# A change to a kernel

A Trainium2 kernel in Tile for eight cores. Each change is traced through the code before it is run; then its result is given, and at the end why.

## The inputs

From the reference program:

~~~python
D_MODEL = 1024
BATCH = 1
SEQ = 256
DEPTH = 1
HEAD_DIM = 64
H_SB = 6
H_MOBA = 5
H_DSA = 5
W_SB = H_SB * HEAD_DIM
W_MOBA = H_MOBA * HEAD_DIM
W_DSA = H_DSA * HEAD_DIM
MOBA_BLOCK = 256
MOBA_TOPK = 3
MOBA_Q_CHUNK = 64
DSA_TOPK_MAX = 256
IDX_HEADS = 8
IDX_DIM = 64
Q_BLOCK = 128
D_FF = -(-8 * D_MODEL // (3 * 256)) * 256
N_BRANCH = 3
D_IN = 3 * W_SB + 3 * W_MOBA + 3 * W_DSA + IDX_HEADS * IDX_DIM + IDX_DIM + IDX_HEADS + N_BRANCH * D_MODEL
RMS_EPS = 1e-6
NEG_BIG = -1e30
ALIBI_HEADS = H_MOBA + H_DSA
kernel_name = "hybrid_sb_moba_dsa_adaln_sandwich"
_drawn_inputs = setup_float32
def setup_float32(seed: int = 0) -> dict:
    key = jax.random.key(0)
    ks = jax.random.split(key, 16)
    nrm = lambda k, shape, s: jax.random.normal(k, shape, jnp.float32) * s
    L, D = DEPTH, D_MODEL
    return {
        "x": nrm(ks[0], (BATCH, SEQ, D), 1.0),
        "c": nrm(ks[1], (BATCH, D), 1.0),
        "w_ada": nrm(ks[2], (L, D, 6 * D), 0.5 * D ** -0.5),
        "b_ada": nrm(ks[3], (L, 6 * D), 0.01),
        "g_pre_mix": 1.0 + nrm(ks[4], (L, D), 0.02),
        "g_post_mix": 1.0 + nrm(ks[5], (L, D), 0.02),
        "w_in": nrm(ks[6], (L, D, D_IN), D ** -0.5),
        "b_gate": nrm(ks[7], (L, N_BRANCH * D), 0.01),
        "w_proj_sb": nrm(ks[8], (L, W_SB, D), W_SB ** -0.5),
        "w_proj_moba": nrm(ks[9], (L, W_MOBA, D), W_MOBA ** -0.5),
        "w_proj_dsa": nrm(ks[10], (L, W_DSA, D), W_DSA ** -0.5),
        "w_o": nrm(ks[11], (L, D, D), D ** -0.5),
        "g_pre_ffn": 1.0 + nrm(ks[12], (L, D), 0.02),
        "g_post_ffn": 1.0 + nrm(ks[13], (L, D), 0.02),
        "w_up": nrm(ks[14], (L, D, 2 * D_FF), D ** -0.5),
        "w_down": nrm(ks[15], (L, D_FF, D), D_FF ** -0.5),
    }
def setup_float32(seed=0):
    import zlib
    import numpy as np
    out = dict(_drawn_inputs(seed))
    spreads = {}
    factors = {'b_ada': 2.875,
     'g_pre_mix': 2.873,
     'g_post_mix': 8.0,
     'b_gate': 21.505,
     'g_pre_ffn': 22.579,
     'g_post_ffn': 33.176}
    for name, (base, spread) in spreads.items():
        noise = np.random.default_rng([zlib.crc32(name.encode()), seed]).standard_normal(out[name].shape)
        drawn = base * np.exp(spread * noise) if base else spread * noise
        out[name] = __import__('jax').numpy.asarray(drawn.astype(out[name].dtype))
    for name, factor in factors.items():
        out[name] = (out[name] * factor).astype(out[name].dtype)
    return out
def setup_inputs():
    return {k: jnp.asarray(v).astype(jnp.bfloat16) for k, v in setup_float32(0).items()}
~~~

## The kernel

This version passes the check below.

~~~python
import numpy as np
from concourse import mybir
import concourse.bass as bass
A = mybir.AluOpType
F = mybir.ActivationFunctionType
X = mybir.AxisListType.X
BF = mybir.dt.bfloat16
F32 = mybir.dt.float32
G8 = [list(range(8))]
ALL = ("core_a", "core_b", "hbm")
NEG = -1e30
def input_shard_spec():
    return {
        "c": (None, ALL),
        "w_ada": (None, ALL, None),
        "w_proj_sb": (None, None, ALL),
        "w_proj_moba": (None, None, ALL),
        "w_proj_dsa": (None, None, ALL),
        "w_o": (None, ALL, None),
        "w_down": (None, ALL, None),
    }
def _consts():
    import ml_dtypes
    bf = ml_dtypes.bfloat16
    q = np.arange(256)[:, None]
    k = np.arange(256)[None, :]
    strict = np.where(k < q, 0.0, 1.0)
    causal = np.where(k <= q, 0.0, 1.0)
    sl = (2.0 ** (-8.0 * np.arange(1, 11) / 10)).astype(np.float32)
    per = np.zeros(16, np.float32)
    per[6:11] = sl[0::2]
    per[11:16] = sl[1::2]
    al = np.zeros((3, 1280), np.float32)
    r = per.copy()
    for i in range(3):
        p = r.astype(bf).astype(np.float32)
        al[i, 512:1024] = np.repeat(p, 32)
        r = r - p
    al[:, 256:512] = np.arange(256, dtype=np.float32)[None]
    rep = NEG * np.tile(np.eye(32, dtype=np.float32), (1, 16))
    tie = np.tile((256.0 - np.arange(256, dtype=np.float32)) * 2.0 ** -110, (32, 1)).astype(np.float32)
    blocks = []
    for i in range(8):
        rows = slice(32 * i, 32 * i + 32)
        blocks += [np.concatenate([strict[rows], causal[rows], rep, tie], 1), al]
    return np.concatenate(blocks, 0).astype(np.float32).astype(bf)
def kernel(tc, ins, outs):
    with tc.manual_schedule():
        _body(tc, ins, outs)
def _body(tc, ins, outs):
    nc = tc.nc
    V, S, T, P = nc.vector, nc.scalar, nc.tensor, nc.gpsimd
    consts_d = nc.inline_tensor(_consts(), name="constsc")
    w_in = ins["w_in"][0]
    SYNC = mybir.DependencyInfo(mybir.DependencyClass.Sync, mybir.DependencyReason.DATA)
    def after(inst, on):
        tc.add_manual_dep(inst.ins, on.ins.name, SYNC, reason="pace")
    with tc.sbuf_pool(name="sb", bufs=1) as sb, tc.psum_pool(name="ps", bufs=1) as psp:
        n = [0]
        def t(shape, dt=F32, name=None):
            n[0] += 1
            return sb.tile(shape, dt, name=name or f"t{n[0]}")
        B = [psp.tile([128, 512], F32, name=f"bank{i}") for i in range(8)]
        x = t([128, 2, 1024], BF, "x")
        cc_ = t([128, 1], BF, "cc_")
        wa = t([128, 2048], BF, "wa")
        xo = t([128, 2, 128], BF, "xo")
        wixk = t([128, 8, 72], BF, "wixk")
        wixq = t([128, 8, 512], BF, "wixq")
        prmA = t([56, 128], BF, "prmA")
        prmB = t([27, 128], BF, "prmB")
        cst = t([35, 1280], BF, "cst")
        mk = cst[0:32, 0:512].rearrange("p (a k) -> p a k", a=2)
        rep = cst[0:32, 512:1024]
        tie = cst[0:32, 1024:1280]
        ralib = cst[:, 512:1024]
        msel = t([35, 256], BF, "msel")
        wqkv = t([128, 8, 384], BF, "wqkv")
        wg = t([128, 8, 3, 128], BF, "wg")
        wp = t([128, 8, 128], BF, "wp")
        wo = t([128, 1024], BF, "wo")
        wa2 = t([128, 4096], BF, "wa2")
        wup = t([128, 8, 2, 352], BF, "wup")
        wd = t([128, 3, 1024], BF, "wd")
        wz = t([128, 512], BF, "wz")
        idf = t([128, 128], F32, "idf")
        idb = t([128, 128], BF, "idb")
        tri = t([128, 128], BF, "tri")
        negs = t([128, 128], BF, "negs")
        eps = t([128, 1], F32, "eps")
        G4 = t([128, 128], F32, "G4")
        repT = t([128, 32], F32, "repT")
        modp = t([128, 16], F32, "modp")
        modall = t([128, 8, 16], F32, "modall")
        modp2 = [t([128, 8 + 16 * i], F32, f"modp2{i}") for i in range(2)]
        modall2 = [t([128, 8, 8 + 16 * i], F32, f"modall2{i}") for i in range(2)]
        kixo = t([128, 32], F32, "kixo")
        kix = t([128, 8, 32], F32, "kix")
        ko = t([128, 256], BF, "ko")
        kall = t([128, 8, 256], BF, "kall")
        vo = t([128, 256], BF, "vo")
        vall = t([128, 8, 256], BF, "vall")
        qs = t([128, 8, 2, 32], BF, "qs")
        qall = t([128, 8, 64], BF, "qall")
        oT = [t([128, 4, 32], BF, f"oT{i}") for i in range(2)]
        oall = [t([128, 4, 8, 32], BF, f"oall{i}") for i in range(2)]
        yp = [t([128, 8, 16, 8], BF, f"yp{i}") for i in range(2)]
        yr = [t([128, 8, 128], BF, f"yr{i}") for i in range(2)]
        h2 = [t([128, 8, 16], BF, f"h2{i}") for i in range(2)]
        h2all = [t([128, 8, 128], BF, f"h2all{i}") for i in range(2)]
        zp = [t([128, 8, n_, 32], BF, f"zp{i}") for i, n_ in enumerate((4, 2, 2))]
        zr = [t([128, 8, 32 * n_], BF, f"zr{i}") for i, n_ in enumerate((4, 2, 2))]
        fo = t([128, 256], BF, "fo")
        foall = t([128, 8, 256], BF, "foall")
        def load(out, in_, on=None):
            d = nc.sync.dma_start(out=out, in_=in_)
            if on is not None:
                after(d, on)
            return d
        xsrc = ins["x"][0].rearrange("(t p) d -> p t d", p=128)
        wqix = w_in[:, 3072:3584].rearrange("(k p) n -> p k n", p=128)
        load(x[:, 0, :], xsrc[:, 0, :])
        S.preload_act_table_set("natural_log_exp_and_others")
        P.dma_start(out=cc_[:], in_=ins["c"][0].rearrange("(p o) -> p o", o=1))
        load(x[:, 1, :], xsrc[:, 1, :])
        P.dma_start(out=wa[:, 0:1024], in_=ins["w_ada"][0, :, 0:1024])
        pid = nc.sync.partition_id()
        load(wa[:, 1024:2048], ins["w_ada"][0, :, 1024:2048])
        load(prmA[0:48, :], ins["b_ada"][0].rearrange("(r p) -> r p", p=128))
        load(prmA[48:56, :], ins["g_pre_mix"][0].rearrange("(r p) -> r p", p=128))
        load(xo[:], ins["x"][0, bass.ds(pid * 32, 32), :].flatten().rearrange("(h p c) -> p h c", h=2, c=128))
        load(wixk[:], w_in[:, 3584:3656].rearrange("(k p) n -> p k n", p=128))
        load(wixq[:, 0:2, :], wqix[:, 0:2, :])
        def warm(k, b=7):
            for _ in range(k):
                T.matmul(B[b][:], wz[:, 0:128], wz[:], start=True, stop=True)
        with tc.collective(
            replica_groups=G8, sems=19,
            shared_outs=[modall[:], modall2[0][:], modall2[1][:], kix[:], kall[:], vall[:], qall[:], oall[0][:], oall[1][:], yr[0][:], yr[1][:], h2all[0][:], h2all[1][:], zr[0][:], zr[1][:], zr[2][:], foall[:]],
        ) as cc:
            ns = [0]
            def send(*pairs, **kw):
                i = ns[0]
                ns[0] += 1
                inc = 0
                for dst, src, kw in pairs:
                    inc += cc.remote_dma_broadcast_einops(dst, src, remote_sem=cc.sems[i], **kw)
                cc.wait_inc(cc.sems[i], inc, acquire=[p[0] for p in pairs])
            AG2 = dict(repeat="R p f -> S p R f")
            AG3 = dict(repeat="R p c f -> S p c R f")
            A2A = dict(rearrange="R p S f -> S p R f")
            V.memset(wz[:], 0.0)
            P.memset(eps[:], 1e-6)
            P.memset(idf[:], 1.0)
            P.affine_select(out=idf[:], in_=idf[:], pattern=[[1, 128]], compare_op=A.is_equal, fill=0.0, base=0, channel_multiplier=-1)
            P.tensor_copy(idb[:], idf[:])
            P.memset(G4[:], 1.0)
            g4 = G4[:].rearrange("p (g a) -> p g a", a=8)
            P.affine_select(out=g4, in_=g4, pattern=[[-8, 16], [0, 8]], compare_op=A.is_ge, fill=0.0, base=0, channel_multiplier=1)
            P.affine_select(out=g4, in_=g4, pattern=[[8, 16], [0, 8]], compare_op=A.is_ge, fill=0.0, base=7, channel_multiplier=-1)
            P.memset(negs[:], -1.0)
            P.affine_select(out=tri[:], in_=negs[:], pattern=[[-1, 128]], compare_op=A.is_ge, fill=0.0, base=0, channel_multiplier=1)
            P.memset(qs[:], 0.0)
            warm(9)
            e = t([128, 1])
            S.activation(e[:], cc_[:], F.Exp, scale=-1.0)
            ss = t([128, 2])
            sso = t([128, 2])
            sq = t([128, 1024])
            sq2 = t([128, 256])
            rst = t([128, 2])
            D = t([128, 2, 2, 128], BF, "D")
            prmT = t([128, 83], F32, "prmT")
            def rsqrt(out, in_):
                S.activation(out, in_, F.Ln, bias=eps[:])
                S.activation(out, out, F.Exp, scale=-0.5)
            S.activation(sq[:], x[:, 0, :], F.Square, scale=1.0 / 32, accum_out=ss[:, 0:1])
            rsqrt(rst[:, 0:1], ss[:, 0:1])
            S.activation(sq[:], x[:, 1, :], F.Square, scale=1.0 / 32, accum_out=ss[:, 1:2])
            V.tensor_scalar(out=e[:], in0=e[:], scalar1=1.0, scalar2=None, op0=A.add)
            V.reciprocal(e[:], e[:])
            ca = t([128, 1])
            V.tensor_tensor(out=ca[:], in0=e[:], in1=cc_[:], op=A.mult)
            chl = t([128, 2], BF)
            V.tensor_copy(chl[:, 0:1], ca[:])
            V.tensor_tensor(out=chl[:, 1:2], in0=ca[:], in1=chl[:, 0:1], op=A.subtract)
            pm = B[4]
            for j in range(16):
                T.matmul(pm[:, 2 * j:2 * j + 2], wa[:, 128 * j:128 * j + 128], chl[:], start=True, stop=True)
            V.tensor_scalar(out=D[:, 0, 0, :], in0=idb[:], scalar1=rst[:, 0:1], scalar2=None, op0=A.mult)
            modi = V.tensor_reduce(out=modp[:], in_=pm[:, 0:32].rearrange("p (j two) -> p j two", two=2), axis=X, op=A.add)
            send((modall[:], modp[:], AG2))
            rT = t([128, 32], F32, "rT")
            for h in range(2):
                V.scalar_tensor_tensor(out=sq2[:, 0:128], in0=xo[:, h, :], scalar=1.0 / 1024, in1=xo[:, h, :], op0=A.mult, op1=A.mult, accum_out=sso[:, h:h + 1])
            V.scalar_tensor_tensor(out=D[:, 0, 1, :], in0=idf[:], scalar=rst[:, 0:1], in1=D[:, 0, 0, :], op0=A.mult, op1=A.subtract)
            T.matmul(B[7][:, 0:56], prmA[:], idb[0:56, 0:56], start=True, stop=True)
            for h in range(2):
                T.matmul(B[6][:, 128 * h:128 * h + 128], xo[:, h, :], idb[:], start=True, stop=True)
            sst = t([128, 2], F32, "sst")
            def xt(tt, j0, j1):
                for j in range(j0, j1):
                    o = (j % 2) * 256 + tt * 128
                    for hl in range(2):
                        T.matmul(B[j // 2][:, o:o + 128], x[:, tt, 128 * j:128 * j + 128], D[:, tt, hl, :], start=(hl == 0), stop=(hl == 1))
            S.copy(prmT[:, 0:56], B[7][:, 0:56])
            for h in range(2):
                T.matmul(B[5][:, 16 * h:16 * h + 16], sso[:, h:h + 1].broadcast_to([128, 128]), g4[:, :, 0], start=True, stop=True)
            xt(0, 0, 8)
            rsqrt(rst[:, 1:2], ss[:, 1:2])
            rsqrt(rT[:], B[5][:, 0:32])
            T.matmul(B[5][:, 32:34], G4[:], sso[:], start=True, stop=True)
            S.activation(D[:, 1, 0, :], idf[:], F.Copy, scale=rst[:, 1:2])
            S.copy(sst[:], B[5][:, 32:34])
            load(wixq[:, 2:4, :], wqix[:, 2:4, :], modi)
            load(wixq[:, 4:8, :], wqix[:, 4:8, :])
            load(prmB[24:27, :], ins["b_gate"][0].rearrange("(b r) -> b r", b=3)[:, bass.ds(pid * 128, 128)])
            for i, nm in enumerate(["g_post_mix", "g_pre_ffn", "g_post_ffn"]):
                load(prmB[8 * i:8 * i + 8, :], ins[nm][0].rearrange("(r p) -> r p", p=128))
            load(cst[:], consts_d[bass.ds(pid * 35, 35), :])
            wada2 = ins["w_ada"][0, :, 2048:6144]
            load(wa2[:, 0:1024], wada2[:, 0:1024])
            warm(2, 4)
            m16 = t([128, 16], F32, "m16")
            xn = t([128, 8, 32], F32, "xn")
            V.tensor_reduce(out=m16[:], in_=modall[:].rearrange("p r f -> p f r"), axis=X, op=A.add)
            V.tensor_tensor(out=m16[:], in0=m16[:], in1=prmT[:, 0:16], op=A.add)
            a1 = t([128, 8], F32, "a1")
            V.scalar_tensor_tensor(out=a1[:], in0=m16[:, 8:16], scalar=1.0, in1=prmT[:, 48:56], op0=A.add, op1=A.mult)
            V.tensor_tensor(out=xn[:].rearrange("p k (h r) -> p h r k", h=2), in0=B[6][:, 0:256].rearrange("p (h r k) -> p h r k", h=2, k=8), in1=rT[:].rearrange("p (h r) -> p h r", h=2).unsqueeze(3).broadcast_to([128, 2, 16, 8]), op=A.mult)
            rhi = t([128, 1], BF)
            rlo = t([128, 1])
            P.tensor_copy(rhi[:], rst[:, 1:2])
            P.tensor_tensor(out=rlo[:], in0=rst[:, 1:2], in1=rhi[:], op=A.subtract)
            P.tensor_scalar(out=D[:, 1, 1, :], in0=idf[:], scalar1=rlo[:], scalar2=None, op0=A.mult)
            xt(1, 0, 8)
            warm(2)
            ho = t([128, 8, 32], F32, "ho")
            V.tensor_tensor(out=ho[:], in0=xn[:], in1=a1[:].unsqueeze(2).broadcast_to([128, 8, 32]), op=A.mult)
            V.tensor_tensor(out=ho[:], in0=ho[:], in1=m16[:, 0:8].unsqueeze(2).broadcast_to([128, 8, 32]), op=A.add)
            hown = t([128, 8, 2, 32], BF, "hown")
            V.tensor_copy(hown[:, :, 0, :], ho[:])
            V.tensor_tensor(out=hown[:, :, 1, :], in0=ho[:], in1=hown[:, :, 0, :], op=A.subtract)
            hT = t([128, 8, 256], BF, "hT")
            def hchunk(j, eng):
                src = B[j // 2][:, (j % 2) * 256:(j % 2) * 256 + 256]
                if eng is S:
                    return S.activation(hT[:, j, :], src, F.Identity, scale=a1[:, j:j + 1], bias=m16[:, j:j + 1])
                return V.tensor_scalar(out=hT[:, j, :], in0=src, scalar1=a1[:, j:j + 1], scalar2=m16[:, j:j + 1], op0=A.mult, op1=A.add)
            for j in range(6):
                hch = hchunk(j, S)
            hchunk(6, V)
            korder = range(8)
            for i, k in enumerate(korder):
                for d in range(2):
                    T.matmul(B[4][64 * d:64 * d + 64, 0:64], wixk[:, k, 0:64], hown[:, i, :, :].rearrange("p a b -> p (a b)"), start=(i == 0), stop=(i == 7), tile_position=(0, 64 * d))
            kixi = V.tensor_reduce(out=kixo[:], in_=B[4][:, 0:64].rearrange("p (a b) -> p b a", a=2), axis=X, op=A.add)
            send((kix[:], kixo[:], AG2))
            hchunk(7, V)
            V.tensor_reduce(out=repT[:], in_=idf[:].rearrange("p (m q) -> p q m", m=4), axis=X, op=A.add)
            for m in range(4):
                for i, k in enumerate(korder):
                    T.matmul(B[6][:, 64 * m:64 + 64 * m], wixq[:, k, 128 * m:128 * m + 128], hown[:, i, :, :].rearrange("p a b -> p (a b)"), start=(i == 0), stop=(i == 7))
            for i, k in enumerate(korder):
                T.matmul(B[5][0:64, 64:72], hown[:, i, :, :].rearrange("p a b -> p (a b)"), wixk[:, k, 64:72], start=(i == 0), stop=(i == 7))
            w32 = t([64, 8], F32, "w32")
            S.copy(w32[:], B[5][0:64, 64:72])
            qix = t([128, 4, 32], F32, "qix")
            V.tensor_reduce(out=qix[:], in_=B[6][:, 0:256].rearrange("p (m a b) -> p m b a", m=4, a=2), axis=X, op=A.add)
            for j in (1, 0, 2):
                for i in range(2):
                    h = pid * 2 + i
                    ge6 = h >= 6
                    ge11 = h >= 11
                    base = h * 64 + ge6 * 768 + ge11 * 640
                    step = 384 - ge6 * 64
                    load(wqkv[:, :, j * 128 + i * 64: j * 128 + i * 64 + 64],
                         w_in[:, bass.ds(base + step * j, 64)].rearrange("(k p) n -> p k n", p=128), kixi if (i, j) == (1, 1) else None)
            def load_wg(b, on=None, k0=0, k1=8):
                load(wg[:, k0:k1, b, :], w_in[128 * k0:128 * k1, bass.ds(pid * 128 + (3656 + 1024 * b), 128)].rearrange("(k p) n -> p k n", p=128), on)
            load_wg(0, None, 0, 4)
            for m in range(4):
                T.matmul(B[7][32 * m:32 * m + 32, 128:130], repT[0:64, :], w32[:, 2 * m:2 * m + 2], start=True, stop=True, tile_position=(0, 32 * m))
            kixf = kix[:].rearrange("p r f -> p (r f)")
            pl = [B[4][:, 0:256], B[5][:, 0:256]]
            for m in range(4):
                for par in range(2):
                    T.matmul(pl[par][32 * m:32 * m + 32, :], qix[64 * par:64 * par + 64, m, :], kixf[64 * par:64 * par + 64, :], start=True, stop=True, tile_position=(64 * par, 32 * m))
            rl = t([128, 2, 256], F32, "rl")
            wv = t([128, 2], F32, "wv")
            lw = t([128, 2, 32], F32, "lw")
            S.copy(wv[:], B[7][:, 128:130])
            for par in range(2):
                V.tensor_scalar(out=lw[:, par, :], in0=repT[:], scalar1=wv[:, par:par + 1], scalar2=None, op0=A.mult)
            S.activation(rl[:, 0, :], pl[0], F.Relu)
            V.tensor_scalar(out=rl[:, 1, :], in0=pl[1], scalar1=0.0, scalar2=None, op0=A.max)
            for kb in range(2):
                T.matmul(B[6 - 4 * kb][32 * kb:32 * kb + 32, 0:128], rep[:, 0:32], mk[:, 1, 128 * kb:128 * kb + 128], start=True, stop=False, tile_position=(0, 32 * kb))
            for kb in range(2):
                T.matmul(B[6 - 4 * kb][32 * kb:32 * kb + 32, 0:128], idb[0:32, 0:32], tie[:, 128 * kb:128 * kb + 128], start=False, stop=False, tile_position=(0, 32 * kb))
            for par in range(2):
                for kb in range(2):
                    T.matmul(B[6 - 4 * kb][32 * kb:32 * kb + 32, 0:128], lw[:, par, :], rl[:, par, 128 * kb:128 * kb + 128], start=False, stop=(par == 1), tile_position=(0, 32 * kb))
            T.matmul(B[4][:, 0:27], prmB[:], idb[0:27, 0:27], start=True, stop=True)
            work = t([64, 128], F32, "work")
            left = t([64, 128], F32, "left")
            orig = t([32, 256], F32, "orig")
            top = t([64, 65], F32, "top")
            topr = t([32, 65], F32, "topr")
            P.memset(top[:, 0:1], 3e38)
            V.tensor_copy(work[0:32, :], B[6][0:32, 0:128])
            S.copy(work[32:64, :], B[2][32:64, 0:128])
            S.copy(prmT[:, 56:83], B[4][:, 0:27])
            S.copy(orig[:, 128:256], work[32:64, :])
            for j in (1, 0):
                for k in range(8):
                    T.matmul(B[j][:, 0:256], wqkv[:, k, 128 * j:128 * j + 128], hT[:, k, :], start=(k == 0), stop=(k == 7))
            for tt in range(2):
                for k in range(8):
                    T.matmul(B[2][:, 128 * tt:128 * tt + 128], hT[:, k, 128 * tt:128 * tt + 128], wqkv[:, k, 256:384], start=(k == 0), stop=(k == 7))
            ki = S.copy(ko[:], B[1][:, 0:256])
            for i in range(2):
                qi = S.activation(qs[64 * i:64 * i + 64, :, i, :], B[0][64 * i:64 * i + 64, 0:256].rearrange("p (s f) -> p s f", s=8), F.Copy, scale=0.125)
            load_wg(0, qi, 4, 8)
            send((kall[:], ko[:], AG2), (qall[:], qs[:].rearrange("p s i f -> p s (i f)"), A2A))
            vi = S.copy(vo[:], B[2][:, 0:256])
            m32 = t([128, 32], F32, "m32")
            vec = t([128, 3, 8], F32, "vec")
            bc = t([128, 3, 16, 8], F32, "bc")
            row = t([128, 3, 128], F32, "row")
            S.preload_act_table_set("softplus")
            send((vall[:], vo[:], AG2))
            m32t = t([128, 4, 24], F32, "m32t")
            def mod_sum(i, c0, c1):
                o = 8 * i
                a_ = modall2[i][:, :, c0 - o:c1 - o]
                b_ = m32t[:, :, 0:c1 - c0]
                P.tensor_tensor(out=b_, in0=a_[:, 0:4, :], in1=a_[:, 4:8, :], op=A.add)
                P.tensor_tensor(out=b_[:, 0:2, :], in0=b_[:, 0:2, :], in1=b_[:, 2:4, :], op=A.add)
                P.tensor_tensor(out=m32[:, c0:c1], in0=b_[:, 0, :], in1=b_[:, 1, :], op=A.add)
                P.tensor_tensor(out=m32[:, c0:c1], in0=m32[:, c0:c1], in1=prmT[:, 16 + c0:16 + c1], op=A.add)
            def rowbc(v_):
                P.tensor_copy(bc[:, v_, :, :], vec[:, v_, :].unsqueeze(1).broadcast_to([128, 16, 8]))
            src_ = work
            for r in range(8):
                V.max(out=top[:, 1 + 8 * r:9 + 8 * r], in_=src_[:])
                if r < 7:
                    V.match_replace(out=left[:], in_to_replace=top[:, 1 + 8 * r:9 + 8 * r], in_values=src_[:], imm_value=-3e38)
                src_ = left
            msk = [None, cst[:, 256:512], msel[:]]
            sc = [None, B[4][:, 0:256], B[5][:, 0:256], B[6][:, 0:256]]
            zt = [B[b][:, 0:384].rearrange("p (b n) -> p b n", b=2) for b in (3, 0)]
            def masks(t4, j0, j1, m, start):
                T.matmul(sc[t4][32 * j0:32 * j1, :], ralib[:, 128 * t4 + 32 * j0:128 * t4 + 32 * j1], msk[m], start=start, stop=not start, tile_position=(0, 32 * j0))
            def scores(t4):
                for j in range(2 if t4 == 1 else 0, 4):
                    h = 4 * t4 + j
                    R, i = h // 2, h % 2
                    T.matmul(sc[t4][32 * j:32 * j + 32, :], qall[:, R, 32 * i:32 * i + 32], kall[:, R, :], start=(h >= 11), stop=(h < 11), tile_position=(0, 32 * j))
            pt = [t([128, 256], BF, f"p{i}") for i in range(4)]
            PT = [t([128, 2, 128], BF, f"PT{i}") for i in range(4)]
            ptb = [None, (B[1][:, 0:128], B[1][:, 128:256]), (B[5][:, 0:128], B[5][:, 128:256]), (B[1][:, 256:384], B[0][:, 384:512])]
            pts = t([128, 2, 192], BF, "pts")
            P.tensor_copy(msel[32:35, :], cst[32:35, 256:512])
            P.memset(pt[1][0:64, :], 0.0)
            P.tensor_copy(orig[:, 0:128], work[0:32, :])
            po = [B[2][:, 256:384], B[4][:, 256:384]]
            lb = [B[4][:, 384:512], B[6][:, 256:384]]
            li = t([128, 4], F32, "li")
            P.memset(li[0:64, 1:2], 1.0)
            nm = t([128, 4], F32, "nm")
            def smax(t4, r0):
                V.tensor_reduce(out=nm[r0:128, t4:t4 + 1], in_=sc[t4][r0:128, :], axis=X, op=A.max, negate=True)
            def sexp(t4, r0):
                S.activation(pt[t4][r0:128, :], sc[t4][r0:128, :], F.Exp, bias=nm[r0:128, t4:t4 + 1], accum_out=li[r0:128, t4:t4 + 1])
            def ptmm(t4):
                for kb in range(2):
                    T.matmul(ptb[t4][kb], pt[t4][:, 128 * kb:128 * kb + 128], idb[:], start=True, stop=True)
            def ptcopy(t4):
                V.tensor_copy(PT[t4][:].rearrange("p a b -> p (a b)"), B[4 * t4 - 3][:, 0:256])
            def pvmm(t4):
                for j in range(4):
                    h = 4 * t4 + j
                    R, i = h // 2, h % 2
                    for kb in range(2):
                        c0 = 128 * kb + 64 * i
                        T.matmul(po[t4 // 2][64 * i:64 * i + 64, 32 * (R % 4):32 * (R % 4) + 32], vall[:, R, c0:c0 + 64], pts[:, kb, 32 * h:32 * h + 32] if h < 6 else PT[t4][:, kb, 32 * j:32 * j + 32], start=(kb == 0), stop=(kb == 1), tile_position=(0, 64 * i))
            rl_ = [t([128, 128], F32, f"rl{i}") for i in range(2)]
            def lmm(t4):
                for i in range(2):
                    T.matmul(lb[t4 // 2][64 * i:64 * i + 64, 64 * (t4 % 2):64 * (t4 % 2) + 64], li[:, t4:t4 + 1].broadcast_to([128, 64]), idf[:].rearrange("p (b i q) -> p b i q", b=2, i=2)[:, :, i, :], start=True, stop=True, tile_position=(0, 64 * i))
            hb = t([128, 3], F32, "hb")
            P.tensor_scalar(out=hb[:], in0=prmT[:, 80:83], scalar1=0.5, scalar2=None, op0=A.mult)
            gt = t([128, 3, 256], F32, "gt")
            pgs = [B[7][:, 0:256], B[3][:, 256:512], B[7][:, 256:512]]
            def gate(b, k0=0, k1=8):
                for k in range(k0, k1):
                    T.matmul(pgs[b], wg[:, k, b, :], hT[:, k, :], start=(k == 0), stop=(k == 7))
            def gtanh(b):
                S.activation(gt[:, b, :], pgs[b], F.Tanh, bias=hb[:, b:b + 1], scale=0.5)
            load_wg(1, vi)
            load(wp[:, 0:3, :], ins["w_proj_sb"][0].rearrange("(k p) n -> p k n", p=128))
            load(wp[:, 3:5, :], ins["w_proj_moba"][0, 0:256].rearrange("(k p) n -> p k n", p=128))
            load(wp[0:64, 5, :], ins["w_proj_moba"][0, 256:320])
            load(wp[64:128, 5, :], ins["w_proj_dsa"][0, 0:64])
            load(wp[:, 6:8, :], ins["w_proj_dsa"][0, 64:320].rearrange("(k p) n -> p k n", p=128))
            load_wg(2)
            for z in zt:
                for kb in range(2):
                    for c0, c1 in ((0, 128), (128, 192)):
                        T.matmul(z[:, kb, c0:c1], mk[:, 0, 128 * kb:128 * kb + 128], rep[:, 0:c1 - c0], start=(kb == 0 and c0 == 0), stop=False)
            masks(2, 0, 3, 1, True)
            masks(1, 2, 4, 1, True)
            gate(0, 0, 2)
            def zmm(z, last):
                for kb in range(2):
                    for R in range(3):
                        T.matmul(z[:, kb, 64 * R:64 * R + 64], kall[:, R, 128 * kb:128 * kb + 128], qall[:, R, :], start=False, stop=(last and kb == 1 and R == 2))
            zmm(zt[0], True)
            zmm(zt[1], False)
            for i in range(1, 4):
                scores(i)
            sp = t([128, 2, 192], F32, "sp")
            sph = t([128, 2, 192], BF, "sph")
            spl = t([128, 2, 192], BF, "spl")
            S.activation(sph[:], zt[0], F.Softplus)
            S.activation(sp[:], zt[0], F.Softplus)
            P.tensor_tensor(out=spl[:], in0=sp[:], in1=sph[:], op=A.subtract)
            S.preload_act_table_set("exp_and_others")
            def suffix(s_, last):
                T.matmul(zt[1][:, 0, :], tri[:], s_[:, 0, :], start=False, stop=False)
                T.matmul(zt[1][:, 0, :], negs[:], s_[:, 1, :], start=False, stop=False)
                T.matmul(zt[1][:, 1, :], tri[:], s_[:, 1, :], start=False, stop=last)
            suffix(sph, False)
            for j in range(8):
                for hl in range(2):
                    T.matmul(B[1][:, j:j + 1], wa2[:, 128 * j:128 * j + 128], chl[:, hl:hl + 1], start=(hl == 0), stop=(hl == 1))
            S.copy(modp2[0][:], B[1][:, 0:8])
            send((modall2[0][:], modp2[0][:], AG2))
            gate(0, 2, 5)
            V.tensor_copy(topr[:], top[32:64, ::-1])
            V.tensor_tensor(out=topr[:], in0=top[0:32, :], in1=topr[:], op=A.min)
            thr = t([32, 1], F32, "thr")
            V.tensor_reduce(out=thr[:], in_=topr[:], axis=X, op=A.max)
            V.scalar_tensor_tensor(out=msel[0:32, :], in0=orig[:], scalar=thr[:], in1=mk[:, 1, :], op0=A.is_lt, op1=A.max)
            masks(2, 3, 4, 2, False)
            masks(3, 0, 4, 2, False)
            suffix(spl, True)
            smax(1, 64)
            smax(2, 0)
            smax(3, 0)
            sexp(1, 64)
            S.activation(pts[:], zt[1], F.Exp)
            ptmm(1)
            V.reciprocal(li[:, 1:2], li[:, 1:2])
            ptcopy(1)
            gate(0, 5, 8)
            pvmm(0)
            pvmm(1)
            sexp(2, 0)
            ptmm(2)
            lmm(1)
            V.tensor_copy(oT[0][:, 0:3, :].rearrange("p a b -> p (a b)"), po[0][:, 0:96])
            V.reciprocal(li[:, 2:3], li[:, 2:3])
            ptcopy(2)
            sexp(3, 0)
            S.copy(rl_[0][:, 96:128], lb[0][:, 96:128])
            V.tensor_tensor(out=oT[0][:, 3, :], in0=po[0][:, 96:128], in1=rl_[0][:, 96:128], op=A.mult)
            send((oall[0][:], oT[0][:], AG3))
            ptmm(3)
            V.reciprocal(li[:, 3:4], li[:, 3:4])
            V.tensor_copy(PT[3][:, 0, :], ptb[3][0])
            S.copy(PT[3][:, 1, :], ptb[3][1])
            lmm(2)
            gate(1, 0, 2)
            pvmm(2)
            lmm(3)
            S.copy(rl_[1][:], lb[1])
            pvmm(3)
            o2 = V.tensor_tensor(out=oT[1][:].rearrange("p a b -> p (a b)"), in0=po[1], in1=rl_[1][:], op=A.mult)
            send((oall[1][:], oT[1][:], AG3))
            load(wo[:], ins["w_o"][0], o2)
            load(wa2[:, 1024:4096], wada2[:, 1024:4096])
            gate(1, 2, 8)
            gtanh(0)
            gtanh(1)
            def mod_rest(bank):
                for j in range(8, 32):
                    T.matmul(bank[:, 2 * j:2 * j + 2], wa2[:, 128 * j:128 * j + 128], chl[:], start=True, stop=True)
                r = V.tensor_reduce(out=modp2[1][:], in_=bank[:, 16:64].rearrange("p (j two) -> p j two", two=2), axis=X, op=A.add)
                send((modall2[1][:], modp2[1][:], AG2))
                return r
            def rowvec(v_, bank, keep=True):
                T.matmul(bank[:, 0:128], bc[:, v_, :, :].rearrange("p r k -> p (r k)"), idf[:], start=True, stop=True)
                if keep:
                    S.copy(row[:, v_, :], bank[:, 0:128])
            mod_sum(0, 0, 8)
            P.tensor_tensor(out=vec[:, 0, :], in0=m32[:, 0:8], in1=prmT[:, 56:64], op=A.mult)
            rowbc(0)
            P.tensor_scalar(out=prmT[:, 32:40], in0=prmT[:, 32:40], scalar1=1.0, scalar2=None, op0=A.add)
            nst = t([128, 2], F32, "nst")
            P.tensor_scalar(out=nst[:], in0=sst[:], scalar1=-1.0, scalar2=None, op0=A.mult)
            P.tensor_tensor(out=sst[:], in0=sst[:], in1=eps[:].broadcast_to([128, 2]), op=A.add)
            gtanh(1)
            gate(2)
            def load_up(g, kh, on=None):
                load(wup[:, 4 * kh:4 * kh + 4, g, :], ins["w_up"][0, 512 * kh:512 * kh + 512, bass.ds(pid * 352 + g * 2816, 352)].rearrange("(k p) n -> p k n", p=128), on)
            Gq = t([128, 128], F32, "Gq")
            W = t([128, 2, 2, 4, 32], F32, "W")
            P.tensor_copy(Gq[:].rearrange("p (a r) -> p a r", a=4), repT[:].unsqueeze(1).broadcast_to([128, 4, 32]))
            P.memset(W[:], 0.0)
            for h in range(2):
                P.tensor_copy(W[:, h, :, :, 16 * h:16 * h + 16], idf[:].rearrange("p (r a j) -> p j a r", a=4, j=2))
            groups = [
                [(0, 0, 128), (1, 0, 128), (2, 0, 128)],
                [(3, 0, 128), (4, 0, 128), (5, 0, 64)],
                [(5, 64, 128), (6, 0, 128), (7, 0, 128)],
            ]
            pb = [B[1][:, 0:256], B[5][:, 0:256], B[6][:, 0:256]]
            def proj(b, i):
                c, r0, r1 = groups[b][i]
                T.matmul(pb[b], wp[r0:r1, c, :], oall[c // 4][r0:r1, c % 4, :, :].rearrange("p r f -> p (r f)"), start=(i == 0), stop=(i == 2))
            mt = [t([128, 256], BF, f"mt{b}") for b in range(2)]
            mu = [t([128, 256], BF, f"mu{b}") for b in range(2)]
            yb = [0, 2, 3, 4]
            def gated(b):
                V.scalar_tensor_tensor(out=mt[0][:] if b == 0 else mu[b - 1][:], in0=gt[:, b, :], scalar=1.0, in1=pb[b], op0=A.add, op1=A.mult)
            def half(ap, h):
                return ap.rearrange("p (R h r) -> p h R r", h=2, r=16)[:, h]
            def ymm(n_, bs):
                for b in bs:
                    for i in range(4):
                        c = 4 * (n_ % 2) + i
                        T.matmul(B[yb[n_]][:, 128 * i:128 * i + 128], wo[:, 128 * c:128 * c + 128], half(mt[b][:], n_ // 2), start=(b == 0 and i == 0), stop=(b == 1 and i == 3))
            for i in range(3):
                proj(0, i)
            gated(0)
            proj(1, 0)
            proj(1, 1)
            proj(1, 2)
            for i in range(3):
                proj(2, i)
            gated(1)
            gtanh(2)
            S.preload_act_table_set("natural_log_exp_and_others")
            gated(2)
            V.tensor_tensor(out=mt[1][:], in0=mu[0][:], in1=mu[1][:], op=A.add)
            def evac(src, dst, k0, scale, eng):
                kn = src.shape[1] // 128
                in_ = src.rearrange("p (k s r) -> p s r k", k=kn, s=8)
                out = dst[:, :, :, k0:k0 + kn]
                if eng is S:
                    return S.activation(out, in_, F.Copy, scale=scale)
                return V.tensor_scalar(out=out, in0=in_, scalar1=scale, scalar2=None, op0=A.mult)
            for i in range(4):
                ymm(i, (0,))
            for i in range(4):
                ymm(i, (1,))
                evac(B[yb[i]][:], yp[i // 2], 4 * (i % 2), 0.5, V if i % 2 == 0 else S)
                if i % 2 == 1:
                    send((yr[i // 2][:], yp[i // 2][:].rearrange("p s r k -> p s (r k)"), A2A))
            rowvec(0, B[1])
            load_up(0, 0, mod_rest(B[5]))
            load_up(0, 1)
            load_up(1, 0)
            load_up(1, 1)
            mod_sum(1, 16, 24)
            P.tensor_tensor(out=vec[:, 1, :], in0=m32[:, 16:24], in1=prmT[:, 64:72], op=A.mult)
            rowbc(1)
            mod_sum(1, 8, 16)
            bc2 = t([128, 2, 4, 32], F32, "bc2")
            x1r = t([128, 256], F32, "x1r")
            row2 = t([128, 256], F32, "row2")
            scr = t([128, 2, 128], F32, "scr")
            scr2 = t([128, 2, 128], F32, "scr2")
            def unshard(src, y):
                for R in range(8):
                    T.matmul(y, src[:, R, :], idb[:], start=(R == 0), stop=(R == 7))
            x1 = t([128, 2, 128], F32, "x1")
            u1 = t([128, 2, 128], F32, "u1")
            q1 = t([128, 2, 3], F32, "q1")
            ssum = t([128, 2, 3], F32, "ssum")
            r1 = t([128, 2], F32, "r1")
            r2 = t([128, 2], F32, "r2")
            xr = t([128, 2, 128], F32, "xr")
            h2t = t([128, 2, 128], BF, "h2t")
            def norm_u(h):
                unshard(yr[h], B[6 + h][:, 0:128])
            def norm_a(h):
                y = B[6 + h][:, 0:128]
                V.tensor_tensor(out=u1[:, h, :], in0=y, in1=row[:, 0, :], op=A.mult)
                S.activation(scr[:, h, :], y, F.Square, scale=1.0 / 32, accum_out=q1[:, h, 0:1])
                if h == 0:
                    S.activation(scr[:, h, :], u1[:, h, :], F.Square, scale=1.0 / 32, accum_out=q1[:, h, 1:2])
                else:
                    V.scalar_tensor_tensor(out=scr[:, 0, :], in0=u1[:, h, :], scalar=1.0 / 1024, in1=u1[:, h, :], op0=A.mult, op1=A.mult, accum_out=q1[:, h, 1:2])
                V.scalar_tensor_tensor(out=scr2[:, h, :], in0=u1[:, h, :], scalar=2.0 / 1024, in1=xo[:, h, :], op0=A.mult, op1=A.mult, accum_out=q1[:, h, 2:3])
            def norm_g(h):
                T.matmul(B[1 - h][:, 0:3], G4[:], q1[:, h, :], start=True, stop=True)
                rsqrt(r1[:, h:h + 1], B[1 - h][:, 0:1])
            xi = [None, None]
            def warm_after(ns_, on=None):
                for n_ in ns_:
                    d = T.matmul(B[3][:, 0:n_], wz[:, 0:128], wz[:, 0:n_], start=True, stop=True)
                    if on is not None:
                        after(d, on)
                        on = None
            def norm_b(h):
                V.tensor_copy(ssum[:, h, :], B[1 - h][:, 0:3])
                a, b = r1[:, h:h + 1], r2[:, h:h + 1]
                V.scalar_tensor_tensor(out=b, in0=ssum[:, h, 1:2], scalar=a, in1=ssum[:, h, 2:3], op0=A.mult, op1=A.add)
                if h == 1:
                    norm_x(h)
                V.scalar_tensor_tensor(out=b, in0=b, scalar=a, in1=nst[:, h:h + 1], op0=A.mult, op1=A.max)
                if h == 0:
                    norm_x(h)
                xi[h] = V.tensor_tensor(out=xr[:, h, :], in0=x1[:, h, :], in1=B[2][:, 0:128], op=A.mult)
                S.activation(b, b, F.Ln, bias=sst[:, h:h + 1])
                S.activation(b, b, F.Exp, scale=-0.5)
            def norm_x(h):
                V.scalar_tensor_tensor(out=x1[:, h, :], in0=u1[:, h, :], scalar=r1[:, h:h + 1], in1=xo[:, h, :], op0=A.mult, op1=A.add)
            def relayout(h, j):
                return T.matmul(B[7][:, 128 * j:128 * j + 128], W[:, h, j, :, :].rearrange("p a r -> p (a r)"), x1[:, h, :], start=(h == 0 and j == 0), stop=(h == 1 and j == 1))
            def norm_c(h):
                S.activation(h2t[:, h, :], xr[:, h, :], F.Copy, scale=r2[:, h:h + 1])
                hp = B[5 + h][:, 256:384]
                T.matmul(hp, h2t[:, h, :], idb[:], start=True, stop=True)
            def norm_d(h):
                hp = B[5 + h][:, 256:384]
                r = V.tensor_tensor(out=h2[h][:], in0=hp.rearrange("p (r k) -> p k r", k=8), in1=m32[:, 8:16].unsqueeze(2).broadcast_to([128, 8, 16]), op=A.add)
                send((h2all[h][:], h2[h][:].rearrange("p k r -> p (k r)"), AG2))
                return r
            norm_u(0)
            norm_u(1)
            norm_a(0)
            norm_a(1)
            norm_g(0)
            norm_g(1)
            rowvec(1, B[2], False)
            norm_b(0)
            relayout(0, 0)
            relayout(0, 1)
            norm_c(0)
            warm_after((256,))
            norm_b(1)
            relayout(1, 0)
            warm_after((512,))
            norm_d(0)
            norm_c(1)
            h2i = norm_d(1)
            relayout(1, 1)
            warm_after((256,))
            mod_sum(1, 24, 32)
            P.tensor_tensor(out=vec[:, 2, :], in0=m32[:, 24:32], in1=prmT[:, 72:80], op=A.mult)
            P.tensor_copy(bc2[:], vec[:, 2, :].rearrange("p (a j) -> p j a", j=2).unsqueeze(3).broadcast_to([128, 2, 4, 32]))
            S.preload_act_table_set("silu_and_others")
            load(wd[:, 0:2, :], ins["w_down"][0, 0:256].rearrange("(k p) n -> p k n", p=128), h2i)
            load(wd[0:96, 2, :], ins["w_down"][0, 256:352])
            at = t([128, 3, 256], BF, "at")
            th = t([128, 2, 3, 128], F32, "th")
            ub = [[0, 1, 5], [6, 2, 3]]
            def up(h, m):
                M = 128 if m < 2 else 96
                bank = B[ub[h][m]]
                for g in range(2):
                    for k in range(8):
                        T.matmul(bank[0:M, 128 * g:128 * g + 128], wup[:, k, g, 128 * m:128 * m + M], h2all[h][:, :, 16 * k:16 * k + 16], start=(k == 0), stop=(k == 7))
                S.activation(th[0:M, h, m, :], bank[0:M, 0:128], F.Silu)
                V.tensor_tensor(out=half(at[0:M, m, :], h), in0=bank[0:M, 128:256].rearrange("p (R r) -> p R r", r=16), in1=th[0:M, h, m, :].rearrange("p (R r) -> p R r", r=16), op=A.mult)
            for h in range(2):
                for m in range(3):
                    up(h, m)
                    if h == 0 and m == 0:
                        S.copy(x1r[:], B[7][:, 0:256])
            zs = [4, 7, 0, 1, 5, 6, 2, 3]
            def down(i, ms):
                c = 2 * (i % 4) + i // 4
                for m in ms:
                    M = 128 if m < 2 else 96
                    T.matmul(B[zs[i]][:, 0:256], wd[0:M, m, 128 * c:128 * c + 128], at[0:M, m, :], start=(m == 0), stop=(m == 2))
            def zevac(i, eng):
                src = B[zs[i]][:, 0:256].rearrange("p (s r) -> p s r", s=8)
                dst = zp[i // 4 + i // 6][:, :, i % 4 if i < 4 else i % 2, :]
                if eng is S:
                    S.copy(dst, src)
                else:
                    V.tensor_copy(dst, src)
            for i in range(4):
                down(i, (0, 1))
            for i in range(8):
                down(i, (2,) if i < 4 else (0, 1, 2))
                zevac(i, S if i % 2 == 0 else V)
                if i in (3, 5, 7):
                    g = i // 4 + i // 6
                    send((zr[g][:], zp[g][:].rearrange("p s a r -> p s (a r)"), A2A))
            S.preload_act_table_set("natural_log_exp_and_others")
            for j in range(2):
                T.matmul(B[4][:, 128 * j:128 * j + 128], bc2[:, j, :, :].rearrange("p a r -> p (a r)"), idf[:], start=True, stop=True)
            V.tensor_copy(row2[:], B[4][:, 0:256])
            u2 = t([128, 256], F32, "u2")
            q2 = t([128, 2], F32, "q2")
            scz = t([128, 256], F32, "scz")
            for j in range(2):
                h_ = slice(128 * j, 128 * j + 128)
                y = B[j][:, 0:128]
                if j == 0:
                    unshard(zr[j], y)
                else:
                    for q in range(2):
                        for R in range(8):
                            T.matmul(y[64 * q:64 * q + 64], zr[1 + q][:, R, :], idb[:], start=(R == 0), stop=(R == 7), tile_position=(0, 64 * q))
                S.activation(scz[:, h_], y, F.Square, scale=1.0 / 32, accum_out=q2[:, j:j + 1])
                V.tensor_tensor(out=u2[:, h_], in0=y, in1=row2[:, h_], op=A.mult)
            for j in range(2):
                T.matmul(B[5][:, 8:9], Gq[:], q2[:, j:j + 1], start=(j == 0), stop=(j == 1))
            rz = t([128, 1], F32, "rz")
            rsqrt(rz[:], B[5][:, 8:9])
            V.scalar_tensor_tensor(out=fo[:], in0=u2[:], scalar=rz[:], in1=x1r[:], op0=A.mult, op1=A.add)
            for i in range(4):
                send((foall[32 * i:32 * i + 32], fo[32 * i:32 * i + 32, :], AG2))
        osrc = outs[0][0].rearrange("(R r) (a c) -> a r R c", r=32, a=4)
        for i in range(4):
            (nc.scalar if i % 2 else nc.sync).dma_start(out=osrc[i], in_=foall[32 * i:32 * i + 32])
~~~

## The check

Each version is built for the chip and then run in the instruction-level simulator with its race detector on. The run must end, and the outputs must be finite and agree with the reference within bounds. A version can fail by a data race, a semaphore race, a deadlock, NaN or inf, wrong values, a read of memory that it has not written, or a refusal by the build. The simulator fills memory that was never written with NaN and refuses most reads of bytes that still belong to an earlier tile. Tile gives a tile its slot at its first write; tiles of one tag take their slots in the order in which the code first writes them, while other ready work may be reordered; a deadlock over slots is found when the kernel is built. The race detector takes semaphore waits and drains, with what follows from them, as order. Queue order serves between TensorE's matmuls and transposes, except in the row-tile case below; on another engine it does not order a compute instruction's write after an earlier compute instruction's read, whatever the distance. It also counts as data races, when nothing orders them, two engines on one PSUM bank and 32-partition quadrant, reads included; two matmuls from different row tiles of one tiling mode into one bank and quadrant; and two Pool instructions in which different Q7 cores both read or both write the same 16 partitions, the cores being counted from each operand's start partition. A wait on an engine's compute instruction covers its earlier compute instructions. Most reads of SBUF or PSUM bytes last written under another tensor's name are refused, padding included.

## Change 1, to the kernel above

~~~diff
--- before.py
+++ after.py
@@ -708,7 +708,9 @@
                 else:
                     for q in range(2):
                         for R in range(8):
-                            T.matmul(y[64 * q:64 * q + 64], zr[1 + q][:, R, :], idb[:], start=(R == 0), stop=(R == 7), tile_position=(0, 64 * q))
+                            for k in range(4):
+                                kk = slice(32 * k, 32 * k + 32)
+                                T.matmul(y[64 * q:64 * q + 64, kk], zr[1 + q][kk, R, :], idb[kk, kk], start=(R == 0), stop=(R == 7), tile_position=(32 * k, 64 * q))
                 S.activation(scz[:, h_], y, F.Square, scale=1.0 / 32, accum_out=q2[:, j:j + 1])
                 V.tensor_tensor(out=u2[:, h_], in0=y, in1=row2[:, h_], op=A.mult)
             for j in range(2):
~~~

### Trace

1. One hunk, in the last but one `for j in range(2)` loop, branch `j == 1`. The K=128 matmul per (q, R) becomes four matmuls over `kk = slice(32 * k, 32 * k + 32)`. Touched: bank `B[1]` columns 0:128 (through `y = B[j][:, 0:128]`), `zr[1]`, `zr[2]`, `idb`, and `tile_position`, now `(32 * k, 64 * q)`. No semaphore, tile or send changes.

2. Shapes. `zr` is `[128, 8, 32 * n_]` with n_ = 2 for indices 1 and 2, so `zr[1 + q][kk, R, :]` is [32, 64]. `idb[kk, kk]` is a [32, 32] identity. The output `y[64 * q:64 * q + 64, kk]` is [64, 32]. K=32, M=64, N=32 agree. First trip q=0, R=0, k=0: partitions 0:64, columns 0:32, position (0, 0). Middle, q=0, R=4, k=2: columns 64:96, position (64, 0). Last, q=1, R=7, k=3: partitions 64:128, columns 96:128, position (96, 64). Is the algebra intact? `idb` is block diagonal, so output column c in kk needs only input rows kk. As pure mathematics, the sum over R of these blocks equals the old product.

3. Are the operands legal? The row position equals the start partition of both SBUF operands (0/32/64/96), the column position equals the output's start partition (0/64), and both inputs are bf16 into an fp32 PSUM tile. The Trainium skill requires just that agreement for a tile position. A 32-row by 64-column tile is not shown elsewhere in this kernel; its nearest relatives are 32x32 in the `rep` seeding and 64x32 in `pl`. No printed rule refuses it, though the skill does not list that mixed size either, so a small build doubt remains.

4. Are the inputs written? `zr[1]` and `zr[2]` are filled by `send((zr[g][:], ...))`, whose `wait_inc` acquires them. `idb` is written in full by `P.tensor_copy(idb[:], idf[:])`. The new reads cover the same bytes as the old ones, under the same names, so this closes.

5. Do the four row tiles meet in one bank and quadrant? At q=0, R=0 the issue is:
   - k=0: row tile 0, `B[1]` partitions 0:64, columns 0:32.
   - k=1: row tile 32, `B[1]` partitions 0:64, columns 32:64.
   - k=2 and k=3: row tiles 64 and 96, the same partitions, columns 64:96 and 96:128.
   All share one tiling mode (K=32, M=64). Disjoint columns do not help: the PSUM page of the Trainium skill states that different row tiles may not access one bank at the same time, and that two TensorE writes from different row tiles of one mode into one bank and quadrant raise the collision.

6. Does anything order k=0 before k=1? Between them there is no instruction of another engine, no wait and no drain; both are issued back to back on the tensor queue. Queue order serves between TensorE instructions except across row tiles, and the scheduling layer adds only queue order there. The later `S.activation(scz[:, h_], y, ...)` waits after the entire loop, too late to separate them. The pair is unordered at the first R, and again for every R and for q=1 in quadrants 2 and 3. This is a race on every schedule.

7. Does the older code show the same pattern harmlessly? In `pl`, row positions 0 and 64 go to `B[4]` and `B[5]` respectively, so par separates the banks. The `kb` seeding uses row 0 throughout. `proj` mixes a 64-row operand with full 128-row ones, which are different tiling modes. None places two row tiles of one mode in one bank unordered, so no precedent clears step 5.

8. Are the accumulation flags sound with k inside R? At R=0, `start=(R == 0)` is set for all four k. By the skill, each start clears the written-bits over the whole 2 KiB bank in the quadrants written. So k=1, 2, 3 clear the bits for columns 0:32, and after k=3 only columns 96:128 are set. At R=1, k=0, 1, 2 find clear bits and overwrite, losing the R=0 contribution in columns 0:96. From R=2 on, all add. Old q loop: one start per quadrant pair covered all 128 columns, so nothing was lost. In this `unshard`, each R contributes its own partial sum, so dropping core 0's share makes y wrong in 96 columns. These errors then pass through `u2` and `q2` into the output.

9. Ranking: the row-tile conflict in `B[1]` is certain and is met at the second new matmul, while the simulation is running with its detector on. The lost R=0 partial sums are also certain. A refusal of the 32x64 tile is the remote alternative. The forecast is a data race in PSUM.

Verdict before the run: it fails with a data race (chance of passing: 2 in 100).

### Result

The version failed with a data race.

~~~text
concourse.bass_interp.WorkerRaceCondition: Worker process crashed during simulation: 1 (exit code 1), 4 (exit code 1), 5 (exit code 1), 6 (exit code 1), 7 (exit code 1), 8 (exit code 1)
Worker 1 raised bass_rust.PsumBankConflict: PSUM bank conflict (core 0): PE WRITE(bank1_103) and the earlier PE WRITE(bank1_103) both use PSUM bank 1, partitions 0-31, and nothing orders them: the earlier instruction is PE instruction #1015 and engine PE is only synchronized with PE instructions through #983. PSUM collision: two Tensor Engine matmuls from different row tiles (stationary operands at SBUF partitions 0 and 32, tiling mode 32x64) write the same PSUM bank quadrant (partitions 0-63 and 0-63) without ordering. The PE array runs different row tiles of one tiling mode concurrently; on  [cut]
Prior Instruction I-1069 :  PE Matmult wait:S[DVE_88]>=91 out=[dt.float32@bank1_103_set:[[512, 64], [1, 32]]] in=[dt.bfloat16@idb_129_set:[[128, 32], [1, 32]], dt.bfloat16@zr1_165_set:[[512, 32], [1, 64]]] start_tensor_calc=True stop_tensor_calc=False tile_size=(32, 64) tile_position=(0, 0) ldweights=False  layer=timed_kernel
Current Instruction I-1070 :  PE Matmult out=[dt.float32@bank1_103_set+32:[[512, 64], [1, 32]]] in=[dt.bfloat16@idb_129_set+4128:[[128, 32], [1, 32]], dt.bfloat16@zr1_165_set+16384:[[512, 32], [1, 64]]] start_tensor_calc=True stop_tensor_calc=False tile_size=(32, 64) tile_position=(32, 0) ldweights=False  layer=timed_kernel
Prior Instruction Traceback:
File "kernel.py", line 49, in kernel
_body(tc, ins, outs)
File "kernel.py", line 713, in _body
T.matmul(y[64 * q:64 * q + 64, kk], zr[1 + q][kk, R, :], idb[kk, kk], start=(R == 0), stop=(R == 7), tile_position=(32 * k, 64 * q))
~~~

## Trying a fix

Steps 5 and 6 found it: I-1069 at tile_position (0, 0) and I-1070 at (32, 0) both write `bank1_103`, mode 32x64. The message is cut. A bank per row tile `k` separates them and also cures step 8's cleared bits; the column blocks then need gathering.

~~~diff
--- before.py
+++ after.py
@@ -711,5 +711,9 @@
                             for k in range(4):
                                 kk = slice(32 * k, 32 * k + 32)
-                                T.matmul(y[64 * q:64 * q + 64, kk], zr[1 + q][kk, R, :], idb[kk, kk], start=(R == 0), stop=(R == 7), tile_position=(32 * k, 64 * q))
+                                T.matmul(B[1 + k][64 * q:64 * q + 64, kk], zr[1 + q][kk, R, :], idb[kk, kk], start=(R == 0), stop=(R == 7), tile_position=(32 * k, 64 * q))
+                    y = scr2[:, 0, :]
+                    for k in range(4):
+                        kk = slice(32 * k, 32 * k + 32)
+                        V.tensor_copy(y[:, kk], B[1 + k][:, kk])
                 S.activation(scz[:, h_], y, F.Square, scale=1.0 / 32, accum_out=q2[:, j:j + 1])
                 V.tensor_tensor(out=u2[:, h_], in0=y, in1=row2[:, h_], op=A.mult)
~~~

Each of `B[1]` to `B[4]` now receives one row tile, and each start clears only its own sum's quadrants. Their earlier contents, the `zs` results and `row2`, are already copied out by tracked reads. The fp32 copies fill all 128 columns of `scr2[:, 0, :]`, which is no longer needed, so no space is added. The message shows that the 32x64 tile builds. The remaining risk is an unforeseen conflict between row tiles. Chance of passing: 93 in 100.

The patched version passed the check.

The pass confirms that the 32x64 tiles are accepted and that one bank per row tile gives outputs within bounds; the patched version was not run on a chip. It cures both the conflict and the lost partial sums without ordering the row tiles. It gives up the single-bank `y`: four copies are added, and the `k=3` matmuls into `B[4]` wait for the `row2` copy out of that bank. No other printed place needs the mend.

## Why change 1 failed

The check and the PSUM page of the Trainium skill give the deciding rule: matmuls from different row tiles of one tiling mode may not write one bank and quadrant unordered. Before the change each matmul used all 128 rows, so there was one row tile and queue order sufficed.

On a chip. The skill measured error 1004 for such writes at four or more fp32 columns per matmul, and these have 32. This kernel's own chip behaviour was not run.

The trace in hindsight. The forecast was right, and steps 5 and 6 decided it.

Step 4 says loosely that the new reads cover the same bytes as the old ones, which holds for `zr` but not for `idb`, of which only the four diagonal 32x32 blocks are now read. They are a part of what was read before, so its conclusion stands.

The result settles step 3's doubt: the 32x64 tile was built and reached the simulator. Step 8's fault never showed by itself, since the conflict came first; it rests on the PSUM page. The patched version lacks it, because each `k` has its own bank and no start clears another column block's bits.

To carry over. When a full-row matmul is split into row tiles, check that different row tiles of one mode never write the same PSUM bank and quadrant unordered, even at disjoint columns, and recount which `start` clears which columns' bits.
